# A change to a kernel

A Trainium2 kernel in raw Bass. Each change is traced through the code before it is run; then its result is given, and at the end why.

## The inputs

From the reference program:

~~~python
D_MODEL = 1024
BATCH = 1
SEQ = 256
DEPTH = 2
N_A = DEPTH // 2
N_B = DEPTH - N_A
H_A = 16
NOPE_A = 64
ROPE_A = 32
V_A = 64
Q_LORA = 768
KV_LORA = 256
WIDTH_A = H_A * V_A
QBLOCK = 128
H_B = 16
HD_B = 64
WIDTH_B = H_B * HD_B
MOBA_BLOCK = 256
MOBA_TOPK = 3
QCHUNK = 8
THETA = 10000.0
LN_EPS = 1e-5
RMS_EPS = 1e-6
ALPHA = (2 * DEPTH) ** 0.25
BETA = (8 * DEPTH) ** (-0.25)
DEPTH_2 = 1
EPS = 1e-6
GRID_W = 64
D_MIX = D_MODEL
GLA_HEADS = 4
GLA_DK = 64
GLA_DV = 128
GLA_KEY_WIDTH = GLA_HEADS * GLA_DK
GLA_WIDTH = GLA_HEADS * GLA_DV
GLA_GATE_RANK = 16
GLA_GATE_NORM = 16.0
GLA_CHUNK = 64
ATT_HEADS = 8
ATT_KV_HEADS = 2
ATT_HEAD_DIM = 64
ATT_WIDTH = ATT_HEADS * ATT_HEAD_DIM
ATT_KV_WIDTH = ATT_KV_HEADS * ATT_HEAD_DIM
Q_BLOCK = 128
ROPE_THETA = 10000.0
N_GROUPS = 8
EXPERTS_PER_GROUP = 8
N_EXPERTS = N_GROUPS * EXPERTS_PER_GROUP
TOP_K = 2
D_EXPERT = 512
MOE_BLOCK = 128
D_IN = 2336
_drawn_inputs = setup_inputs
def setup_inputs(seed=0):
    out = dict(first_inputs(seed))
    for name, value in second_inputs(seed + 1).items():
        if name != "x":
            out[name + "_2"] = value
    return out
def setup_inputs(seed=0):
    import zlib
    import numpy as np
    out = dict(_drawn_inputs(seed))
    spreads = {}
    factors = {'mla_q_norm': 8.0,
     'mla_kv_norm': 8.0,
     'gla_up_fwd_bias_2': 3.324,
     'gla_up_bwd_bias_2': 2.951,
     'gla_out_gain_2': 6.815,
     'q_norm_gain_2': 3.028,
     'k_norm_gain_2': 4.171,
     'att_out_gain_2': 3.177,
     'norm2_gain_2': 2.891,
     'b_group_2': 6.954,
     'b_expert_2': 8.0,
     'final_gain_2': 2.834}
    for name, (base, spread) in spreads.items():
        noise = np.random.default_rng([zlib.crc32(name.encode()), seed]).standard_normal(out[name].shape)
        drawn = base * np.exp(spread * noise) if base else spread * noise
        out[name] = __import__('jax').numpy.asarray(drawn.astype(out[name].dtype))
    for name, factor in factors.items():
        out[name] = (out[name] * factor).astype(out[name].dtype)
    return out
~~~

## The kernel

This version passes the check below. Parts that the changes do not touch are left out, as marked.

~~~python
from contextlib import ExitStack
import numpy as np
import concourse.bass as bass
from concourse import mybir
ALU = mybir.AluOpType
ACT = mybir.ActivationFunctionType
AX = mybir.AxisListType
F32 = mybir.dt.float32
F32R = mybir.dt.float32r
BF16 = mybir.dt.bfloat16
I32 = mybir.dt.int32
P = 128
D = 1024
SEQ = 256
TILES = SEQ // P
KD = D // P
# ... lines 17 to 34 left out
SLOTS = 32
GROUP = 4
ROUNDS = NE // GROUP
PASSES = SEQ // SLOTS
BIG = 1e30
RING = 6
FRONT = 4
FRONT_SLOT = (4, 0, 2, 3)
SLOT = 4096
LAG = 2
BLOCKS = (
# ... lines 46 to 69 left out
JOB = {job: n for n, job in enumerate(JOBS)}
def block_of(job):
    name, b, _ = job
    first = min(i for i, x in enumerate(BLOCKS) if x[0] == name)
    if (name, b) == ("moba_w_kv", 3):
        return first + 7
    return first if name == "mla_w_ukv" else first + b
LAST_JOB = [max(n for n, job in enumerate(JOBS) if block_of(job) == b) for b in range(len(BLOCKS))]
# ... lines 78 to 93 left out
for _n, (_name, _w) in enumerate((("mla", 4), ("ln0t0", 1), ("ln0t1", 1), ("ln1t0", 1), ("ln1t1", 1),
# ... lines 95 to 102 left out
def shape_constants():
# ... lines 104 to 121 left out
    src, dst = i[:, None], i[None, :]
# ... lines 123 to 125 left out
    out = {
# ... lines 127 to 136 left out
        "iota": np.tile(np.arange(1, SLOTS + 1), (P, 1)),
# ... lines 138 to 146 left out
def build(nc, t):
    where, const_cols = const_layout()
    with ExitStack() as ctx:
# ... lines 150 to 153 left out
        bank = [ctx.enter_context(nc.psum_tensor(f"bank{i}", [P, 512], F32)) for i in range(8)]
# ... lines 155 to 167 left out
        ring = sb("ring", [P, RING, SLOT])
        ring_lo = shared("ring_lo", [P, RING, SLOT], ring_at)
        consts = sb("consts", [P, const_cols])
        res = sb("res", [P, TILES, D])
# ... lines 172 to 174 left out
        expert_area = nc.alloc_sbuf_tensor_at("expert_area", [P, KD * SEQ], F32, offset=xt_at)
# ... lines 176 to 179 left out
        gate = within_spare("gate", [P, TILES, D], 0)
# ... lines 181 to 184 left out
        pair_probs_t = [within_spare(f"pair_probs_t{n}", [P, 512], at) for n, at in enumerate((3072, 3584, SLOT + 2752, SLOT + 3264))]
        latent_row = within_spare("latent_row", [P, D], 3072)
# ... lines 187 to 194 left out
        wide = sb("wide", [P, TILES, D])
        mixed_lo = shared("mixed_lo", [P, TILES, D], wide_at)
        val_at = aligned()
        val = sb("val", [P, TILES, D])
        stage_at = aligned()
        stage = sb("stage", [P, 4, 512])
        early_down = nc.alloc_sbuf_tensor_at("early_down", [P, SLOT], F32, offset=val_at)
# ... lines 202 to 208 left out
        values_hi = [shared(f"values_hi{n}", [P, SLOT // 2], at) for n, at in enumerate((qk_at, val_at))]
        stage_hi = [shared(f"stage_hi{n}", [P, SLOT // 2], at) for n, at in enumerate((qk_at + 4 * 6144, stage_at))]
        latents_hi = [shared(f"latents_hi{n}", [P, SLOT // 2], at) for n, at in enumerate((wide_at, spare_at + 8192))]
# ... lines 212 to 241 left out
        q_in = qk[:, 4608:5632].rearrange("p (d a s) -> p d a s", d=2, a=2)
        k_out = qk[:, 5632:6656].rearrange("p (t d n) -> p t d n", t=2, d=2)
        gla_t = qk[:, 6656:7680].rearrange("p (c s) -> p c s", c=4)
        z_t = qk[:, 7680:7936]
        gla_qk = stage[:, 0:2, :]
        decay = stage[:, 2:4, :]
        state = stage.rearrange("p n (a e) -> p n a e", a=2)
        state_b = val[:, :, 512:1024].rearrange("p t (a e) -> p t a e", a=2)
        att_q = gate[:, :, 512:1024]
        key_rows = wide[:, :, 0:320]
        k_padded = gate[:, :, 512:1024]
        group_probs_t = [probs_t.rearrange("p a b -> p (a b)"), tmp[:, 0, 0:512]]
        up_w = probs[0:33, 2:4, :].rearrange("p a b -> p (a b)")
        masked = wide[:, :, 512:1024]
        masked_back = tmp[:, :, 0:512]
        final_row = tmp[:, 1, :]
        extra = qk.rearrange("p (m n) -> p m n", m=2)
        picked = expert_area[:, 0:1024].rearrange("p (c s) -> p c s", c=KD)
        weighted = expert_area[:, 1280:1536].rearrange("p (t s) -> p t s", t=2)
        back = expert_area[:, 1536:1792]
        picked_pairs = expert_area[:, 0:1024].rearrange("p (c s) -> p c s", c=2 * KD)
# ... lines 263 to 273 stand in the diff
        top1, best1, top1_negative, top2, best2, ratio = (small[:, a:a + 2] for a in (168, 170, 172, 174, 176, 178))
        share, share1, share2 = (small[:, a:a + 2] for a in (180, 182, 184))
        logits = small[:, 0:2 * (NG + NE)].rearrange("p (t n) -> p t n", t=TILES)
        routing = tmp[:, 0, :].rearrange("p (t n) -> p t n", t=TILES)
        g_work, g_low = routing[:, :, 0:NG], routing[:, :, NG:2 * NG]
        work1, hot1, second, work2, chosen, part2 = (routing[:, :, a:a + NE] for a in (16, 80, 144, 208, 272, 336))
        q_scale = small[:, 192:194]
        logit_bank = bank[6:8]
        ranks_in = [bank[6][:, P:P + NE], bank[2][:, 0:NE]]
        counts_in = bank[3][:, 0:NE]
        routed = wide.rearrange("p t (c k) -> p t c k", c=KD)
        last_weighted = tmp[:, 0, 0:4 * P].rearrange("p (e t s) -> p e t s", e=2, t=TILES)
        last_back = tmp[:, 0, 4 * P:8 * P]
        first_stream = tmp[:, 1, :].rearrange("p (c s) -> p c s", c=KD)
        last_out = [weighted.rearrange("p t s -> p (t s)"), onehot.rearrange("p t s -> p (t s)")]
        final_sum = [[bank[4], bank[5]], [bank[6], bank[7]]]
        final_gain = early_down[0:1, 0:D]
        idle_bank = bank[1]
        hidden_in = bank[2][:, 0:2 * P]
        hidden_pair_in = [hidden_in, bank[0][:, 0:2 * P]]
        first_set = ring[:, 0:4, :].rearrange("p (m k) n -> p m (k n)", m=2)
        weight_sets = [first_set, second_set]
        back_in, down_in = bank[3][:, 0:2 * P], bank[3][:, 2 * P:4 * P]
# ... lines 297 to 378 left out
        gate_up_landed = [sem(f"gate_up_landed{i}") for i in range(2)]
        down_landed = [sem(f"down_landed{i}") for i in range(2)]
# ... lines 381 to 386 left out
        silu_done = sem("silu_done")
        hidden_ready = sem("hidden_ready")
        hidden_t_ready = sem("hidden_t_ready")
        down_in_psum = sem("down_in_psum")
# ... lines 391 to 463 left out
        def piece_of(b, piece):
            size = BLOCKS[b][1] // 2 * BLOCKS[b][3]
            k = 2 * SPLIT.index(b) + piece + 4
            if BLOCKS[b][0] == "mla_w_ukv":
                at = slice(1024 * piece, 1024 * piece + 1024)
                w, lo = (a[:, slot_of(b), :].rearrange("p (c n) -> p c n", c=2)[:, :, at] for a in (ring, ring_lo))
                return k, w, lo, hi_of(b, piece).rearrange("p (c n) -> p c n", c=2)
            at = slice(size * piece, size * (piece + 1))
            return k, ring[:, slot_of(b), at], ring_lo[:, slot_of(b), at], hi_of(b, piece)
        def quarter_of(i, b=0):
            at = slice(1024 * i, 1024 * i + 1024)
            return ring[:, slot_of(b), at], ring_lo[:, slot_of(b), at], ring_lo[:, (5, 1)[b], at]
# ... lines 476 to 492 left out
        def _(sp):
# ... lines 494 to 496 left out
            for i in range(4):
                if i < 3:
                    part = (slice(0, 256), slice(256, 512), slice(512, D))[i]
# ... lines 500 to 502 left out
            def load_small():
                for at, src in ((slice(0, Q_LORA), t["mla_q_norm"]), (slice(Q_LORA, D), t["mla_kv_norm"])):
# ... lines 505 to 528 left out
            for b, (name, kc, first, n) in enumerate(BLOCKS):
# ... lines 530 to 534 left out
                src = (w if name == "moba_w_kv" else w[0])[:, first:first + n].rearrange("(c p) n -> p c n", p=P)
                dst = ring[:, slot_of(b), 0:kc * n].rearrange("p (c n) -> p c n", c=kc)
                sp.dma_start(dst, src).then_inc(block_landed[b % FRONT], 16)
                if b == 13:
                    load_router()
                if b == 2:
                    load_small()
                    sp.dma_start(consts[:, P:], t["consts"][:, P:]).then_inc(consts_landed, 16)
            def gate_or_up(name, e, dst, signal):
                src = t[name][0, bass.ds(e, 1)].rearrange("e (p c) f -> p (e c f)", c=KD)
                sp.dma_start(dst, src).then_inc(signal, 16)
            def down(e, dst, signal):
                src = t["w_down_2"][0, bass.ds(e, 1)].rearrange("e (p k) n -> p (e k n)", k=4)
                sp.dma_start(dst, src).then_inc(signal, 16)
            def load_expert(e, parity, gate_up_free, down_free):
                gate_up_free()
                for k, name in enumerate(("w_gate_2", "w_up_2")):
                    gate_or_up(name, e, ring[:, 2 * parity + k, :], gate_up_landed[parity])
                down_free()
                down(e, ring[:, 4 + parity, :], down_landed[parity])
            def load_pair(e, q, frees):
                for name, k, free in (("w_gate_2", 0, frees[0]), ("w_up_2", 1, frees[1])):
# ... lines 557 to 565 stand in the diff
                return lambda: sp.wait_ge(hidden_in_psum, count)
            def down_taken(count):
                return lambda: sp.wait_ge(down_in_psum, count)
            def load_further_experts(first, rounds, before=0):
                with sp.Fori(0, rounds) as r:
                    for i in range(GROUP):
                        taken = before + first + GROUP * r + (GROUP - 1 + i)
                        load_expert(GROUP * r + (first + GROUP + i), i % 2, hidden_taken(taken), down_taken(taken))
            def load_further_pairs(first, rounds):
                with sp.Fori(0, rounds) as r:
# ... lines 576 to 583 stand in the diff
                hidden_taken(e - 1)()
                for half in range(2):
                    at = slice(4 * half, 4 * half + 4)
                    for k, name in enumerate(("w_gate_2", "w_up_2")):
                        src = t[name][0, e].rearrange("(p c) f -> p c f", c=KD)
                        sp.dma_start(gate_up[:, k, at], src[:, at]).then_inc(last_gate_up_landed[half], 16)
                down_taken(e - 1)()
                src = t["w_down_2"][0, e].rearrange("(p k) n -> p (k n)", k=4)
                for n, ks in enumerate(LAST_DOWN):
                    at = slice(D * ks[0], D * (ks[-1] + 1))
                    sp.dma_start(ring[:, 5, at], src[:, at]).then_inc(last_down_landed[n], 16)
            def load_late_down(n):
                if n == 0:
                    sp.wait_ge(logits_in_psum, 1)
                if n % 2:
                    sp.wait_ge(res_kept, n + 1)
                    sp.wait_ge(routed_ready, n // 2 + 1)
                if n == 2:
                    sp.wait_ge(gates_ready, 1)
                src = t["w_down_2"][0, 3].rearrange("(p k) n -> p k n", k=4)
                sp.dma_start(late_down[n], src[:, n, :]).then_inc(first_down_landed[3], 16)
            def load_first_experts():
                projected("w_in_2", 3)
                gate_or_up("w_gate_2", 0, ring[:, 0, :], first_gate_up_landed[0])
                projected("w_in_2", 4)
                down(0, ring[:, 2, :], first_down_landed[0])
                sp.wait_ge(decay_in_psum, 2)
                sp.wait_ge(gqa_ready, 2)
                gate_or_up("w_up_2", 3, spare[:, 1, :], first_gate_up_landed[3])
                sp.wait_ge(gla_intra, 2)
                down(2, early_down[:], first_down_landed[2])
                gate_or_up("w_up_2", 1, extra[:, 1, :], first_gate_up_landed[1])
                sp.wait_ge(scores_in_psum, UNIT0["g"] + UNITS_G)
                gate_or_up("w_gate_2", 1, extra[:, 0, :], first_gate_up_landed[1])
                sp.wait_ge(gla_gated, 2)
                sp.wait_ge(out_in_psum, OUT0["g"] + TILES)
                gate_or_up("w_gate_2", 3, spare[:, 0, :], first_gate_up_landed[3])
                projected("w_out_2", 0)
                down(1, ring[:, 5, :], first_down_landed[1])
                gate_or_up("w_gate_2", 2, ring[:, 3, :], first_gate_up_landed[2])
                load_late_down(0)
                projected("w_out_2", 1)
                gate_or_up("w_up_2", 0, ring[:, 1, :], first_gate_up_landed[0])
                gate_or_up("w_up_2", 2, ring[:, 4, :], first_gate_up_landed[2])
# ... lines 628 to 630 left out
            for part in range(4):
                if part < 3:
                    sp.wait_ge(first_part_used, part + 1)
                else:
                    hidden_taken(1)()
                at = slice(1024 * part, 1024 * part + 1024)
                for k, name in enumerate(("w_gate_2", "w_up_2")):
                    sp.dma_start(ring[:, k, at], t[name][0, 4].rearrange("(p c) f -> p (c f)", c=KD)[:, at]).then_inc(
                        second_gate_up_landed[0], 16)
                if part == 2:
                    load_late_down(2)
            down_taken(1)()
            down(5, ring[:, 2, :], second_down_landed[1])
            hidden_taken(2)()
            for k, name in enumerate(("w_gate_2", "w_up_2")):
                gate_or_up(name, 6, extra[:, k, :], second_gate_up_landed[2])
            down_taken(2)()
            down(4, ring[:, 5, :], second_down_landed[0])
            hidden_taken(3)()
            for k, name in enumerate(("w_gate_2", "w_up_2")):
                gate_or_up(name, 5, ring[:, 3 + k, :], second_gate_up_landed[1])
            down_taken(3)()
            down(6, early_down[:], second_down_landed[2])
            hidden_taken(4)()
            for k, name in enumerate(("w_gate_2", "w_up_2")):
                gate_or_up(name, 7, spare[:, k, :], second_gate_up_landed[3])
            down_taken(5)()
            down(7, ring[:, 5, :], second_down_landed[3])
# ... lines 659 to 670 stand in the diff
            most = sp.value_load(largest[0:1, 0:1], min_val=0, max_val=SEQ)
            with sp.If(most > SLOTS):
                with sp.Fori(1, PASSES) as p:
                    for e in range(GROUP):
                        load_expert(e, e % 2, hidden_taken(NE * p + (e - 1)), down_taken(NE * p + (e - 1)))
                    load_further_experts(0, ROUNDS - 1, NE * p)
            for n, (tile, at) in enumerate(((0, 0), (0, 512), (1, 512))):
                half = slice(at, at + 512)
                sp.wait_ge(out_ready, n + 1)
                sp.dma_start(t["out"][0, tile * P:(tile + 1) * P, half], wide[:, tile, half]).then_inc(out_stored, 16)
            sp.wait_ge(out_stored, 16 * 4)
        @block.gpsimd
        def _(pool):
            def scale_gla_heads(r, n):
                pool.wait_ge(rsqrt_done, n + 1)
                for tile in range(TILES):
                    o = wide[:, tile, 0:512]
                    o3 = o.rearrange("p (h d) -> p h d", h=4)
                    nc.gpsimd.tensor_tensor(o3, o3, r[:, 4 * tile:4 * tile + 4].rearrange(
                        "p (h a) -> p h a", a=1).to_broadcast([P, 4, GDV]), ALU.mult).then_inc(gla_normed, 1)
# ... lines 691 to 707 left out
            def queries_in():
# ... lines 709 to 711 left out
                for n, (tile, way) in enumerate([(i, j) for i in range(TILES) for j in range(2)]):
# ... lines 713 to 733 left out
        def _(act):
# ... lines 735 to 774 left out
            def split_hi(b, piece, chunks=range(4)):
                k, w, _, hi = piece_of(b, piece)
                if piece == 0 and chunks[0] == 0:
# ... lines 778 to 783 left out
                else:
                    n, first_gain = BLOCKS[b][3], WEIGHT_GAIN[BLOCKS[b][0]] + 4 * piece
                    for c in chunks:
                        gain = gain_cols[:, first_gain + c:first_gain + c + 1]
                        last = nc.scalar.mul(hi[:, n * c:n * c + n], w[:, n * c:n * c + n], gain)
                if chunks[-1] == 3:
# ... lines 790 to 840 left out
            for n, job in enumerate([("mla_w_uq", b, tile) for b in range(4) for tile in range(TILES)]):
# ... lines 842 to 852 left out
            for n, job in enumerate([("mla_w_ukv", b, tile) for b in range(4) for tile in range(TILES)]):
# ... lines 854 to 882 left out
            def softmax_pairs(kind):
                for p in range(PAIRS):
                    if kind == "b" and 12 <= p < 14:
                        for chunks in (range(2), range(2, 4)):
                            split_hi(block_of(("w_in_2", 0, 0)), p - 12, chunks)
# ... lines 888 to 947 left out
            for n, (b, tile) in enumerate([(b, tile) for b in range(2) for tile in range(TILES)]):
# ... lines 949 to 973 left out
            for k, (w, b) in enumerate((("gla_up_fwd_2", "gla_up_fwd_bias_2"), ("gla_up_bwd_2", "gla_up_bwd_bias_2"))):
# ... lines 975 to 1045 left out
            for tile in range(TILES):
                act.wait_ge(proj_in_sbuf, JOB["w_out_2", 1, tile] + 1)
                squares(res[:, tile, :], 186 + tile, unused).then_inc(sumsq_done, 1)
# ... lines 1049 to 1059 left out
            def silu_gate(n, i, of=0):
                act.wait_ge(hidden_in_psum, GROUP * n + (i + 1))
                nc.scalar.activation(act_g_pair[of], hidden_pair_in[of][:, 0:P], ACT.Silu).then_inc(silu_done, 1)
            def drain_down(n, i):
                act.wait_ge(down_in_psum, GROUP * n + (i + 1))
                nc.scalar.copy(expert_out[SLOTS * i:SLOTS * i + SLOTS, 0:256], down_in[0:32, :])
                nc.scalar.copy(expert_out[SLOTS * i:SLOTS * i + SLOTS, 256:512],
                               down_in[32:64, :]).then_inc(down_drained_act, 1)
# ... lines 1068 to 1073 left out
            with act.Fori(2, ROUNDS - 1) as r:
                for q in range(2):
                    for parity in range(2):
                        silu_gate(r, 2 * q + parity, parity)
                    for parity in range(2):
                        drain_down(r, 2 * q + parity)
# ... lines 1080 to 1082 left out
            for i in range(GROUP):
# ... lines 1084 to 1086 left out
                else:
                    act.wait_ge(down_in_psum, NE - GROUP + i + 1)
                    nc.scalar.copy(last_out[i - 2][0:64, :], down_in[0:64, :]).then_inc(down_drained_act, 1)
            with act.If(most > SLOTS):
# ... lines 1091 to 1093 left out
            for tile in range(TILES):
# ... lines 1095 to 1097 left out
                for half in range(2):
                    k = 2 * tile + half
                    last = nc.scalar.activation(expert_area[:, 512 * k:512 * k + 512], final_sum[tile][half][:],
# ... lines 1101 to 1108 left out
        def _(dve):
# ... lines 1110 to 1146 left out
            def split_lo(b, pieces=(0, 1), chunks=range(4)):
                for piece in pieces:
# ... lines 1149 to 1151 left out
                    if BLOCKS[b][0] not in WEIGHT_GAIN:
                        if len(chunks) < 4:
                            at = slice(n * chunks[0], n * (chunks[-1] + 1))
                            w, lo, hi = w[:, at], lo[:, at], hi[:, at]
                        last = nc.vector.tensor_tensor(lo, w, hi.bitcast(F32), ALU.subtract)
                    else:
                        first_gain = WEIGHT_GAIN[BLOCKS[b][0]] + 4 * piece
                        for c in chunks:
# ... lines 1160 to 1163 left out
                    if chunks[-1] == 3:
                        last.then_inc(split_ready, 1)
            def mix_lo(tile):
                for half in range(2):
                    n = tr[0]
                    dve.wait_ge(x_hi_drained, 16 + 2 * tile + half + 1)
                    chunks = slice(4 * half, 4 * half + 4)
                    dst = mixed_lo[:, tile, 512 * half:512 * half + 512].rearrange("p (c s) -> p c s", s=P)
                    nc.vector.tensor_tensor(dst, tr_bank[n % 2][:].rearrange("p (c s) -> p c s", s=P),
                                            xt_hi[:, chunks, tile * P:tile * P + P].bitcast(F32),
# ... lines 1174 to 1218 left out
            for tile in range(TILES):
                if tile == 0:
                    dve.wait_ge(latent_row_landed, 32)
                for n, at in enumerate((slice(0, Q_LORA), slice(Q_LORA, D))):
# ... lines 1223 to 1342 left out
            def attention_pairs(kind, beside=(), first=0):
                for step in range(PAIRS + 2):
                    if first <= step < PAIRS:
# ... lines 1346 to 1385 left out
            attention_pairs("a", first=2)
            def ask_norm1(tile):
                rs, column = f"norm1t{tile}", 18 + tile
                dve.wait_ge(sumsq_done, 2 + tile + 1)
                ask(rs, nc.vector.tensor_scalar(variances(rs), small[:, column:column + 1], 1 / D, RMS_EPS,
# ... lines 1391 to 1414 left out
            def output_side(layer, name, first, second):
# ... lines 1416 to 1420 left out
                first()
# ... lines 1422 to 1533 left out
            for tile in range(TILES):
                at = slice(HD * tile, HD * tile + HD)
                for x, heads, first, k in ((att_q[:, tile, :], QH, 0, 0), (att_kv[:, tile, 0:128], KVH, QH, 2)):
                    x3 = x.rearrange("p (h d) -> p h d", h=heads)
                    link(nc.vector.tensor_tensor(x3, x3, r[:, 10 * tile + first:10 * tile + first + heads].rearrange(
# ... lines 1539 to 1545 left out
            for n, (tile, way) in enumerate([(i, j) for i in range(TILES) for j in range(2)]):
# ... lines 1547 to 1614 left out
            def first_out_lo(*chunks):
                return lambda: split_lo(first_out, (1,), chunks)
# ... lines 1617 to 1635 left out
            def ask_norm2(tile):
                dve.wait_ge(sumsq_done, 4 + tile + 1)
                ask(f"norm2t{tile}", nc.vector.tensor_scalar(variances(f"norm2t{tile}"), small[:, 186 + tile:187 + tile],
                                                             1 / D, RMS_EPS, ALU.mult, ALU.add))
# ... lines 1640 to 1676 left out
            def onehot_of(r, tile):
                nc.vector.tensor_tensor(
                    onehot[:, tile, :].rearrange("p (e s) -> p e s", e=GROUP),
                    const("iota").rearrange("p (e s) -> p e s", e=1).to_broadcast([P, GROUP, SLOTS]),
                    rank[:, tile, bass.ds(GROUP * r, GROUP)].rearrange("p (e s) -> p e s", s=1).to_broadcast(
                        [P, GROUP, SLOTS]), ALU.is_equal).then_inc(onehot_ready, 1)
# ... lines 1683 to 1698 left out
            onehot_of(0, 1)
            def onehots(r):
                for tile in range(TILES):
                    onehot_of(r, tile)
            def weights(r, n):
                dve.wait_ge(onehot_ready, 3 * n + 2)
                for tile in range(TILES):
                    last = nc.vector.tensor_tensor(
                        weighted[:, tile, :].rearrange("p (e s) -> p e s", e=GROUP),
                        onehot[:, tile, :].rearrange("p (e s) -> p e s", e=GROUP),
                        gates[:, tile, bass.ds(GROUP * r, GROUP)].rearrange("p (e s) -> p e s", s=1).to_broadcast(
                            [P, GROUP, SLOTS]), ALU.mult)
                last.then_inc(onehot_ready, 1)
            def take_picked(n):
                for half in range(2):
                    dve.wait_ge(picked_in_psum, 2 * n + (half + 1))
                    gains = pick_gain[:, 4 * half:4 * half + 4].rearrange("p (c a) -> p c a", a=1)
                    nc.vector.tensor_tensor(picked[:, 4 * half:4 * half + 4, :],
                                            bank[half][:].rearrange("p (c s) -> p c s", c=4),
                                            gains.to_broadcast([P, 4, P]), ALU.mult).then_inc(picked_ready, 1)
# ... lines 1719 to 1732 stand in the diff
                nc.vector.tensor_copy(expert_out[SLOTS * i:SLOTS * i + SLOTS, 768:1024],
                                      down_in[96:128, :]).then_inc(down_drained_dve, 1)
            def expert_round(r, n, following=True, taken=False):
                if not taken:
                    weights(r, n)
                    take_picked(n)
                if following:
                    dve.wait_ge(onehot_ready, 3 * n + 3)
                    onehots(r + 1)
                take_back(n)
                for i in range(GROUP):
                    hidden_of(GROUP * n + i)
                    drain_down(n, i)
            def take_picked_pairs(n):
                for half in range(2):
                    dve.wait_ge(picked_in_psum, 2 * n + (half + 1))
                    gains = pair_gain[:, 8 * half:8 * half + 8].rearrange("p (c a) -> p c a", a=1)
                    nc.vector.tensor_tensor(picked_pairs[:, 8 * half:8 * half + 8, :],
                                            bank[half][:].rearrange("p (c s) -> p c s", c=8),
                                            gains.to_broadcast([P, 8, 64]), ALU.mult).then_inc(picked_ready, 1)
            def paired_round(r):
                weights(r, r)
                take_picked_pairs(r)
                dve.wait_ge(onehot_ready, 3 * r + 3)
                onehots(r + 1)
# ... lines 1758 to 1764 stand in the diff
                weights(n, n)
                dve.wait_ge(onehot_ready, 3 * n + 3)
                for e in range(2):
                    slots = slice(P - SLOTS * (2 - e), P - SLOTS * (1 - e))
                    for tile in range(TILES):
                        last = nc.vector.tensor_copy(
                            last_weighted[:, e, tile, :].rearrange("p (j s) -> p j s", j=4),
                            weighted[:, tile, slots].rearrange("p (j s) -> p j s", j=1).to_broadcast([P, 4, SLOTS]))
                last.then_inc(last_weighted_ready, 1)
                take_picked(n)
                take_back(n)
                for i in range(GROUP):
                    hidden_of(GROUP * n + i)
                    if i == 0:
                        dve.wait_ge(last_back_in_psum, 1)
                        nc.vector.tensor_copy(last_back, bank[0][:]).then_inc(last_back_ready, 1)
                    if i < 2:
                        drain_down(n, i)
                        dve.wait_ge(row_in_psum, i + 1)
                        nc.vector.tensor_copy(final_row[:, 512 * i:512 * i + 512], idle_bank[:]).then_inc(row_ready, 1)
                    else:
                        dve.wait_ge(down_in_psum, GROUP * n + i + 1)
                        nc.vector.tensor_copy(last_out[i - 2][64:P, :], down_in[64:P, :]).then_inc(down_drained_dve, 1)
            take_picked(0)
            dve.wait_ge(total_in_psum, 1)
            link(nc.vector.tensor_reduce(small[:, 190:191], counts_in, AX.X, ALU.max))
            nc.vector.tensor_copy(largest[:], small[:, 190:191]).then_inc(routing_ready, 1)
            dve.wait_ge(gates_exp, 2)
            link(nc.vector.scalar_tensor_tensor(share, ratio, 1.0, g_sum, ALU.add, ALU.mult))
            link(nc.vector.reciprocal(share1, share))
            link(nc.vector.tensor_tensor(share2, share1, ratio, ALU.mult))
            for tile in range(TILES):
                at = slice(tile, tile + 1)
                last = nc.vector.tensor_scalar(part2[:, tile, :], work2[:, tile, :], best2[:, at], share2[:, at],
                                               ALU.is_equal, ALU.mult)
            link(last)
            for tile in range(TILES):
                last = nc.vector.scalar_tensor_tensor(gates[:, tile, :], hot1[:, tile, :], share1[:, tile:tile + 1],
                                                      part2[:, tile, :], ALU.mult, ALU.add)
            last.then_inc(gates_ready, 1)
            dve.wait_ge(gates_ready, 1)
# ... lines 1806 to 1811 stand in the diff
            most = dve.value_load(largest[0:1, 0:1], min_val=0, max_val=SEQ)
            last_round(ROUNDS - 1)
            with dve.If(most > SLOTS):
                dve.wait_ge(final_in_psum, TILES)
                with dve.Fori(1, PASSES) as p:
                    dve.wait_ge(onehot_ready, 3 * ROUNDS * p)
                    nc.vector.tensor_scalar(rank[:], rank[:], -float(SLOTS), None, ALU.add).then_inc(rank_moved, 1)
                    dve.wait_ge(rank_moved, p)
                    onehots(0)
                    with dve.Fori(0, ROUNDS - 1) as r:
                        expert_round(r, ROUNDS * p + r)
                    expert_round(ROUNDS - 1, ROUNDS * p + (ROUNDS - 1), False)
                dve.wait_ge(sum_in_psum, ALL_SUMS)
            def ask_final(tile):
                dve.wait_ge(final_squared, tile + 1)
                a = 144 + 2 * tile
                link(nc.vector.tensor_tensor(small[:, 148 + tile:149 + tile], small[:, a:a + 1], small[:, a + 1:a + 2],
                                             ALU.add))
                ask(f"finalt{tile}", nc.vector.tensor_scalar(variances(f"finalt{tile}"), small[:, 148 + tile:149 + tile],
                                                             1 / D, RMS_EPS, ALU.mult, ALU.add))
            dve.wait_ge(row_ready, 2)
# ... lines 1833 to 1850 left out
        def _(pe):
            tr = [0]
            def transposes(blocks):
# ... lines 1854 to 1856 left out
                for i, x in enumerate(blocks):
# ... lines 1858 to 1863 left out
            def project_piece(job, piece, chunks=range(4)):
# ... lines 1865 to 1875 left out
                if piece == 0 and chunks[0] == 0:
                    pe.wait_ge(proj_in_sbuf, n - 1)
                for c in chunks[:per]:
# ... lines 1879 to 1883 left out
                    for n, (x, w) in enumerate(((x_hi[at], hi), (x_hi[at], lo), (whole_lo, hi))):
                        last = nc.tensor.matmul(dst, x, w[:, c, :], start=(piece == 0 and c == 0 and n == 0),
                                                stop=(piece == 1 and c == per - 1 and n == 2))
                if piece == 1 and chunks[-1] == 3:
# ... lines 1888 to 1928 left out
            def attention_pairs(kind, score, values, beside, first=0):
# ... lines 1930 to 1944 left out
                for step in range(PAIRS + 3):
                    if first <= step < PAIRS:
# ... lines 1947 to 2131 left out
            for i, n in enumerate((0, 2, 1, 3)):
# ... lines 2133 to 2231 left out
            for tile in range(TILES):
                for h in range(GH):
                    pair, odd = h // 2, h % 2
                    rows = slice(GDK * odd, GDK * odd + GDK)
                    for j in range(2):
                        chunk = 2 * tile + j
                        ways = [(0, chunk - 1)] * (chunk > 0) + [(1, NCHUNK - 2 - chunk)] * (chunk < NCHUNK - 1)
                        for k, (way, step) in enumerate(ways):
# ... lines 2240 to 2262 left out
            def router(tile, chunks):
                xt_ready()
                turned = xt[:, :, 0:P] if tile else first_stream
                for c in chunks:
                    last = nc.tensor.matmul(logit_bank[tile][:, 0:NG + NE], turned[:, c, :], router_w[:, c, :],
# ... lines 2268 to 2332 left out
                        last = nc.tensor.matmul(bank[c // 4][:, P * (c % 4):P * (c % 4) + P],
                                                routed[:, tile, c, :], onehot[:, tile, :], start=(tile == 0),
                                                stop=(tile == TILES - 1))
                    if c % 4 == 3:
                        last.then_inc(picked_in_psum, 1)
            def turn_weights(n):
                pe.wait_ge(onehot_ready, 3 * n + 3)
                for tile in range(TILES):
                    last = nc.tensor.transpose(back_in[:, P * tile:P * tile + P], weighted[:, tile, :], ident)
                last.then_inc(back_in_psum, 1)
            def gate_and_up(i, gate_up, chunks, released=False):
                both = gate_up.rearrange("p m (c j q) -> p m c j q", c=KD, j=4)
                for c in chunks:
                    for j in range(4):
                        last = nc.tensor.matmul(hidden_in[SLOTS * j:SLOTS * j + SLOTS, :],
                                                picked[:, c, SLOTS * i:SLOTS * i + SLOTS],
                                                both[:, :, c, j, :], start=(c == 0), stop=(c == KD - 1))
                    if c == KD - 1:
                        last.then_inc(hidden_in_psum, 1)
                    elif released and c % 2:
# ... lines 2353 to 2367 stand in the diff
            def gate_up_of(n, i):
                if n == 0:
                    return (ring[:, 0:2, :], extra, ring[:, 3:5, :], spare)[i]
                if n == 1 and i >= 2:
                    return (extra, spare)[i - 2]
                if n == 1:
                    return ring[:, 3 * (i % 2):3 * (i % 2) + 2, :]
                return ring[:, 2 * (i % 2):2 * (i % 2) + 2, :]
            def down_of(n, i):
                if n == 0:
                    return (ring[:, 2, :], ring[:, 5, :], early_down, late_down)[i]
                if n == 1:
                    return (ring[:, 5, :], ring[:, 2, :], early_down, ring[:, 5, :])[i]
                return ring[:, 4 + i % 2, :]
            def expert(n, i, fixed=None, unsignalled=0):
                x = GROUP * n + i
                gate_up, down_w = gate_up_of(fixed, i), down_of(fixed, i)
                if fixed == 0:
                    pe.wait_ge(first_gate_up_landed[i], 32)
                elif fixed == 1:
                    pe.wait_ge(second_gate_up_landed[i], 32 if i else 128)
                else:
                    pe.wait_ge(gate_up_landed[i % 2], 64 * (n - (ROUNDS - 1)) + (32 * (ROUNDS - 3) + 32 * (i // 2) + 32
                                                                           - 32 * unsignalled * (i % 2)))
                if i == 0:
                    for half in range(2):
                        pe.wait_ge(picked_ready, 2 * n + half + 1)
                        gate_and_up(i, gate_up, range(4 * half, 4 * half + 4), fixed == 0)
                    turn_weights(n)
                else:
                    gate_and_up(i, gate_up, range(KD))
# ... lines 2399 to 2403 left out
                else:
                    pe.wait_ge(down_landed[i % 2], 32 * (n - 2) + (16 * (i // 2) + 16 - 16 * unsignalled * (i % 2)))
                if i:
                    down_drained(x)
                down(down_w, range(4))
# ... lines 2409 to 2416 left out
            def pick_pairs(n):
# ... lines 2418 to 2420 left out
                for c in range(2 * KD):
                    for tile in range(TILES):
                        for parity in range(2):
                            last = nc.tensor.matmul(
                                bank[c // 8][64 * parity:64 * parity + 64, 64 * (c % 8):64 * (c % 8) + 64],
                                rows[:, tile, c % 8, :, c // 8], slots[:, tile, :, parity, :], start=(tile == 0),
# ... lines 2427 to 2429 left out
            def pair_gate_up(q):
                both = weight_sets[q].rearrange("p m (c j n) -> p m c j n", c=2 * KD, j=4)
                for c in range(2 * KD):
                    for parity in range(2):
                        rows = slice(64 * parity, 64 * parity + 64)
                        for j in range(4):
                            last = nc.tensor.matmul(hidden_pair_in[parity][SLOTS * j:SLOTS * j + SLOTS, :],
                                                    picked_pairs[rows, c, SLOTS * q:SLOTS * q + SLOTS],
                                                    both[rows, :, c, j, :], start=(c == 0), stop=(c == 2 * KD - 1))
                        if c == 2 * KD - 1:
                            last.then_inc(hidden_in_psum, 1)
            def paired_round(n):
                pick_pairs(n)
                for q in range(2):
                    pe.wait_ge(gate_up_landed[q], 32 * (n - 2) + 32)
                    if q == 0:
                        pe.wait_ge(picked_ready, 2 * n + 2)
                    nc.tensor.matmul(bank[2][0:SLOTS, 4 * P - SLOTS:4 * P], ident[:, 0:SLOTS], ident[:, 0:SLOTS],
                                     start=True, stop=True)
                    pair_gate_up(q)
                    if q == 0:
                        turn_weights(n)
# ... lines 2452 to 2461 stand in the diff
                    pick_first(1)
                else:
                    pick_tokens(n)
                for i in range(GROUP):
                    expert(n, i, fixed, unsignalled)
                sum_round(n)
            def spread_row(half):
                nc.tensor.matmul(idle_bank[:], const("ones")[0:1, :], final_gain[:, 512 * half:512 * half + 512],
                                 start=True, stop=True).then_inc(row_in_psum, 1)
            def stay_awake(n):
                pairs = consts[:, 0:2 * P].bitcast(BF16)
                for _ in range(n):
                    nc.tensor.matmul(idle_bank[:], pairs[:, 0:P], pairs, start=True, stop=True)
            def last_round(n):
                pick_tokens(n)
                expert(n, 0)
                pe.wait_ge(last_weighted_ready, 1)
                for e in range(2):
                    for tile in range(TILES):
                        k = TILES * e + tile
# ... lines 2482 to 2488 left out
                rows = slice(0, SLOTS * 2)
# ... lines 2490 to 2497 left out
                def packed_sums(e):
                    pe.wait_ge(last_back_ready, 1)
                    down_drained(GROUP * n + e + 3)
                    for turn in range(2):
                        pe.wait_ge(final_begun, 2 * e + turn + 1)
                        for tile, j in ((0, turn), (0, 2 + turn), (1, 1 - turn), (1, 3 - turn)):
                            rows = slice(SLOTS * j, SLOTS * j + SLOTS)
# ... lines 2505 to 2515 left out
                for half in range(2):
                    pe.wait_ge(last_gate_up_landed[half], 32)
                    gate_and_up(i, ring[:, 2:4, :], range(4 * half, 4 * half + 4))
# ... lines 2519 to 2521 left out
                for landed_down, ks in zip(last_down_landed, LAST_DOWN):
                    pe.wait_ge(landed_down, 16)
                    down(ring[:, 5, :], ks)
# ... lines 2525 to 2532 left out
            with pe.If(most > SLOTS):
# ... lines 2534 to 2548 left out
~~~

## The check

Each version is built for the chip and then run in the instruction-level simulator with its race detector on. The run must end, and the outputs must be finite and agree with the reference within bounds. A version can fail by a data race, a semaphore race, a deadlock, NaN or inf, wrong values, a read of memory that it has not written, or a refusal by the build. The simulator fills memory that was never written with NaN and refuses most reads of bytes that still belong to an earlier tile. The race detector takes semaphore waits and drains, with what follows from them, as order. Queue order serves between TensorE's matmuls and transposes, except in the row-tile case below; on another engine it does not order a compute instruction's write after an earlier compute instruction's read, whatever the distance. It also counts as data races, when nothing orders them, two engines on one PSUM bank and 32-partition quadrant, reads included; two matmuls from different row tiles of one tiling mode into one bank and quadrant; and two Pool instructions in which different Q7 cores both read or both write the same 16 partitions, the cores being counted from each operand's start partition. A wait on an engine's compute instruction covers its earlier compute instructions. Most reads of SBUF or PSUM bytes last written under another tensor's name are refused, padding included.

## Change 1, to the kernel above

~~~diff
--- before.py
+++ after.py
@@ -263,11 +263,12 @@
         act_g = expert_area[:, 1792:1920]
         hidden = expert_area[:, 1920:2048]
         act_g_pair = [act_g, expert_area[:, 1024:1152]]
-        hidden_pair = [hidden, expert_area[:, 1152:1280]]
+        hidden_zeros = early_down[:, 2048:2560].rearrange("p (w n) -> p w n", w=2)
+        hidden_pair_t = early_down[:, 2560:3072].rearrange("p (w n) -> p w n", w=2)
+        down_pair = ring[:, 4:6, :].rearrange("p k n -> p (k n)")
         unused = consts[:, where["cum_fwd"][0]:where["iota"][0]]
         expert_out = unused[:, 0:1024]
         hidden_t = unused[:, 1024:1152]
-        hidden_t_pair = [hidden_t, unused[:, 1408:1536]]
         onehot = unused[:, 1152:1408].rearrange("p (t s) -> p t s", t=2)
         g_exp = small[:, 200:216].rearrange("p (t n) -> p t n", t=TILES)
         g_top, g_best, g_negative, g_sum = (small[:, a:a + 2] for a in (160, 162, 164, 166))
@@ -557,9 +558,10 @@
                     free()
                     src = t[name][0, bass.ds(e, 2)].rearrange("e (p c) f -> (e p) (c f)", c=2 * KD)
                     sp.dma_start(weight_sets[q][:, k, :], src).then_inc(gate_up_landed[q], 16)
+                frees[2]()
                 for parity in range(2):
-                    frees[2 + parity]()
-                    down(e + parity, ring[:, 4 + parity, :], down_landed[parity])
+                    src = t["w_down_2"][0, bass.ds(e + parity, 1)].rearrange("e (f k) n -> f (e k n)", k=2 * 4)
+                    sp.dma_start(down_pair[parity::2, :], src).then_inc(down_landed[parity], 16)
             def projected(name, b):
                 sp.wait_ge(proj_in_psum, JOB[name, b, TILES - 1] + 1)
             def hidden_taken(count):
@@ -576,8 +578,7 @@
                     for q in range(2):
                         e = GROUP * r + (first + 2 * q)
                         used = hidden_taken(GROUP * r + (first + 2 * q - 2))
-                        load_pair(e, q, (used, used, down_taken(GROUP * r + (first + 2 * q - 1)),
-                                         down_taken(GROUP * r + (first + 2 * q))))
+                        load_pair(e, q, (used, used, down_taken(e)))
             def load_last_expert():
                 e = NE - 1
                 gate_up = ring[:, 2:4, :].rearrange("p m (c f) -> p m c f", c=KD)
@@ -659,12 +660,17 @@
             def fifth_used():
                 hidden_taken(6)()
                 down_taken(6)()
-            load_pair(8, 0, (hidden_taken(5), fifth_used, hidden_taken(6), down_taken(8)))
-            load_pair(10, 1, (hidden_taken(8), hidden_taken(7), down_taken(9), down_taken(10)))
+            load_pair(8, 0, (hidden_taken(5), fifth_used, down_taken(8)))
+            load_pair(10, 1, (hidden_taken(8), hidden_taken(7), down_taken(10)))
             load_further_pairs(3 * GROUP, ROUNDS - 4)
             e = NE - GROUP
-            load_expert(e, 0, hidden_taken(e - 2), down_taken(e - 1))
-            load_expert(e + 1, 1, hidden_taken(e - 2), down_taken(e))
+            hidden_taken(e - 2)()
+            for i in range(2):
+                for k, name in enumerate(("w_gate_2", "w_up_2")):
+                    gate_or_up(name, e + i, ring[:, 2 * i + k, :], gate_up_landed[i])
+            down_taken(e)()
+            for i in range(2):
+                down(e + i, ring[:, 4 + i, :], down_landed[i])
             load_expert(e + 2, 0, hidden_taken(e + 1), down_taken(e + 1))
             load_last_expert()
             sp.wait_ge(routing_ready, 1)
@@ -1719,14 +1725,21 @@
             def take_back(n):
                 dve.wait_ge(back_in_psum, n + 1)
                 nc.vector.tensor_copy(back, back_in).then_inc(back_ready, 1)
-            def hidden_of(x, of=0):
+            def hidden_of_pair(x, of):
                 dve.wait_ge(silu_done, x + 1)
-                gate_up = [a.rearrange("p (q k) -> p k q", k=4)
+                gate_up = [a.rearrange("p (q k) -> p k q", k=8)
                            for a in (act_g_pair[of], hidden_pair_in[of][:, P:2 * P])]
-                nc.vector.tensor_tensor(hidden_pair[of].rearrange("p (k q) -> p k q", k=4), *gate_up,
-                                        ALU.mult).then_inc(hidden_ready, 1)
+                own = hidden_zeros[:, of, :].rearrange("p (k q e) -> p k q e", k=8, e=2)[:, :, :, of]
+                nc.vector.tensor_tensor(own, *gate_up, ALU.mult).then_inc(hidden_ready, 1)
                 dve.wait_ge(hidden_ready, x + 1)
-                nc.vector.transpose(hidden_t_pair[of], hidden_pair[of]).then_inc(hidden_t_ready, 1)
+                nc.vector.transpose(hidden_pair_t[:, of, :], hidden_zeros[:, of, :]).then_inc(hidden_t_ready, 1)
+            def hidden_of(x):
+                dve.wait_ge(silu_done, x + 1)
+                gate_up = [a.rearrange("p (q k) -> p k q", k=4) for a in (act_g, hidden_in[:, P:2 * P])]
+                nc.vector.tensor_tensor(hidden.rearrange("p (k q) -> p k q", k=4), *gate_up, ALU.mult).then_inc(
+                    hidden_ready, 1)
+                dve.wait_ge(hidden_ready, x + 1)
+                nc.vector.transpose(hidden_t, hidden).then_inc(hidden_t_ready, 1)
             def drain_down(n, i):
                 dve.wait_ge(down_in_psum, GROUP * n + i + 1)
                 nc.vector.tensor_copy(expert_out[SLOTS * i:SLOTS * i + SLOTS, 512:768], down_in[64:96, :])
@@ -1758,7 +1771,7 @@
                 take_back(r)
                 for q in range(2):
                     for parity in range(2):
-                        hidden_of(GROUP * r + (2 * q + parity), parity)
+                        hidden_of_pair(GROUP * r + (2 * q + parity), parity)
                     for parity in range(2):
                         drain_down(r, 2 * q + parity)
             def last_round(n):
@@ -1806,6 +1819,7 @@
             weights(0, 0)
             expert_round(0, 0, taken=True)
             expert_round(1, 1)
+            nc.vector.memset(hidden_zeros, 0.0)
             with dve.Fori(2, ROUNDS - 1) as r:
                 paired_round(r)
             dve.wait_ge(routing_ready, 1)
@@ -2353,15 +2367,23 @@
                         last.then_inc(first_part_used, 1)
             def hidden_turned(x):
                 pe.wait_ge(hidden_t_ready, x + 1)
-            def down(down_w, chunks, turned=hidden_t):
+            def down(down_w, chunks):
                 w = down_w if isinstance(down_w, list) else [down_w[:, D * k:D * k + D] for k in range(4)]
                 for k in chunks:
                     for j in range(4):
                         last = nc.tensor.matmul(down_in[SLOTS * j:SLOTS * j + SLOTS, :],
-                                                turned[:, SLOTS * k:SLOTS * k + SLOTS],
+                                                hidden_t[:, SLOTS * k:SLOTS * k + SLOTS],
                                                 w[k][:, 256 * j:256 * j + 256], start=(k == 0), stop=(k == 3))
                 if k == 3:
                     last.then_inc(down_in_psum, 1)
+            def down_of_pair(parity):
+                for k in range(8):
+                    for j in range(4):
+                        last = nc.tensor.matmul(down_in[SLOTS * j:SLOTS * j + SLOTS, :],
+                                                hidden_pair_t[:, parity, SLOTS * k:SLOTS * k + SLOTS],
+                                                down_pair[:, D * k + 256 * j:D * k + 256 * j + 256],
+                                                start=(k == 0), stop=(k == 7))
+                last.then_inc(down_in_psum, 1)
             def down_drained(x):
                 pe.wait_ge(down_drained_act, x)
                 pe.wait_ge(down_drained_dve, x)
@@ -2452,10 +2474,12 @@
                     for parity in range(2):
                         i = 2 * q + parity
                         hidden_turned(GROUP * n + i)
-                        pe.wait_ge(down_landed[parity], 32 * (n - 2) + (16 * q + 16))
+                        if parity == 0:
+                            for landed in down_landed:
+                                pe.wait_ge(landed, 32 * (n - 2) + (16 * q + 16))
                         if i:
                             down_drained(GROUP * n + i)
-                        down(ring[:, 4 + parity, :], range(4), hidden_t_pair[parity])
+                        down_of_pair(parity)
                 sum_round(n)
             def expert_round(n, fixed=None, unsignalled=0):
                 if fixed == 0:
~~~

### Trace

1. Hunks in order.
 - Views: `hidden_pair[1]` and `hidden_t_pair` go. `hidden_zeros` is `early_down` columns 2048 to 2559, `hidden_pair_t` columns 2560 to 3071, and `down_pair` is ring slots 4 and 5 as 8192 columns.
 - `load_pair`: one free instead of two. Each expert's down weights go to every second partition of `down_pair`, still on `down_landed[parity]`.
 - `load_further_pairs`: the down free is `down_taken(e)`.
 - SP tail: pairs 8 and 10 have three frees. Experts 60 and 61 are loaded as gates of both, then `down_taken(e)`, then both downs.
 - DVE: `hidden_of_pair` is new, `hidden_of` loses its parity, `paired_round` calls the new one, and a memset of `hidden_zeros` follows round 1.
 - PE: `down` loses `turned`, `down_of_pair` accumulates over 8 chunks, and both `down_landed` are awaited at parity 0.

2. Do hidden units and weight rows still meet? For a pair, `both` splits columns as `(c j n)`, so `hidden_pair_in[of][32j+s, n]` is unit 128j+n. With `k=8`, n = 8q+k and q runs 0 to 15. `own` places it at column 32k+2q+of. The 32x32 block transpose gives `hidden_pair_t[32j+2q+of, of, 32k+s]`. The DMA puts row 8f+k of expert `parity` on partition 2f+parity, at column 1024k. Unit 128j+8q+k has f = 16j+q, hence partition 32j+2q+parity. The two agree, and the other parity's partitions meet zeros.

3. Shapes. `own` is [128, 8, 16], as are both inputs, one in SBUF and one in PSUM. The source `"e (f k) n -> f (e k n)"` gives [64, 8192], and `down_pair[parity::2, :]` also has 64 partitions of 8192. Its partition step lies in dim 0, where the Trainium skill's DMA page takes the partition from. Each matmul has K=128, M=32, N=256 in half of bank 3, starting at k=0 and stopping at k=7. These are legal forms.

4. Who writes the zeros, and is the area free? Expert 6's down weights are in `early_down`, read by PE in round 1. DVE's `expert_round(1, 1)` ends with `dve.wait_ge(down_in_psum, GROUP * n + i + 1)` at 8, which covers expert 6's matmuls. The memset comes after that. It has no increment, but `weights(2, 2)` then increments `onehot_ready`, and `dve.wait_ge(onehot_ready, 3 * r + 3)` at 9 needs it: rounds 0 and 1 gave 6, `onehots(2)` gave 2, and `weights` gives the ninth. That wait covers the memset before the first `own` write. `final_gain` uses columns 0 to 1023 only. The zeros persist because plane 0 is rewritten at even columns only and plane 1 at odd ones.

5. Reuse of `hidden_zeros` and `hidden_pair_t`. The next write to plane `of` follows a silu of the next pair. That follows `pair_gate_up` of that pair, which PE issues after `hidden_turned` for both parities and after both downs. The transpose's read and PE's reads are therefore finished, through `hidden_t_ready`, then `hidden_in_psum`, then `silu_done`. The RAW between `own` and the transpose has `dve.wait_ge(hidden_ready, x + 1)`. Ordered.

6. Is `down_pair` free when overwritten? Pair 8: slot 4 last held expert 5's up weights and slot 5 expert 7's down. `down_taken(8)` follows both in PE order. Pair 10: `down_taken(10)` means experts 8 and 9 are done. In the loop, e = 12 waits 12, e = 34 waits 34, e = 58 waits 58, and each count includes both experts of the preceding pair. Experts 60 and 61 wait `down_taken(60)`, after 58 and 59. No bytes are overwritten early.

7. Can the single free deadlock? Pair 10's gates are issued before `down_taken(10)`, which needs only pair 8's gates and downs. The same holds at 58: `down_taken(58)` needs pair 56. At the tail, `down_taken(60)` needs pair 58's gates and downs, both already issued. It progresses.

8. `down_landed` counts. Round 2 waits 16 and 32, and round 14 waits 400 and 416 on each. Every new down DMA on a semaphore comes after `down_taken` of the pair that waited on the previous one, and PE awaits both at parity 0. One set of increments per wait.

9. `gate_up_landed` counts, by the same question. In the loop, `used` for e = 58 is `hidden_taken(56)`, so pair 54, the previous user of `gate_up_landed[1]`, has been consumed. Now the tail. After pair 58's gates are started on `gate_up_landed[1]`, SP passes `down_taken(58)`, starts the two downs, passes `hidden_taken(58)`, starts expert 60's gate and up on `gate_up_landed[0]`, then expert 61's on `gate_up_landed[1]`.

10. What do those waits say about pair 58? `hidden_taken(58)` is met by pair 56's `pair_gate_up(0)` in round 14. `down_taken(58)` is met by the downs of 56 and 57, the end of the q = 0 half. Only afterwards does PE reach `pe.wait_ge(gate_up_landed[q], 32 * (n - 2) + 32)` with q = 1, n = 14, which is 416. So SP may add expert 61's 32 while PE stands at that wait and pair 58's own 32 are still arriving. The base is 384, so 416 can be reached by 16 from pair 58 and 16 from expert 61.

11. Does queue order rescue it? The Trainium skill's DMA page says completion is not FIFO per issuing engine, and that two DMAs in flight sharing one semaphore let a wait pass before the earlier has landed. No. In the kernel before the change, `load_expert(e, 0, hidden_taken(e - 2), down_taken(e - 1))` stood before expert 61's gates. `down_taken(59)` needs expert 58's down, which PE issues after the 416 wait, so the increments were separated. The reordering drops that wait: `down_taken(e)` now stands behind the gates.

12. Neighbours. Expert 60's gates use semaphore 0, whose last user, pair 56, is proved consumed by `hidden_taken(58)`. Expert 61's bytes go to ring slots 2 and 3, free by the same wait, so this is no data race on the destination. Expert 62's gates follow `hidden_taken(61)`, and the further passes begin after later waits. The defect stays with `gate_up_landed[1]`.

13. Weighing. The values, the zeros, the buffer frees and the PSUM use hold on the printed lines. The remaining uncertainty is how the detector treats the interleaved partitions of the two down DMAs, which are disjoint, and whether it reports increments of two loads on one semaphore. The missing order holds whatever the timing. The forecast is a semaphore race on `gate_up_landed[1]`, between pair 58's and expert 61's gate and up loads, at PE's wait for 416.

Verdict before the run: it fails with a semaphore race (chance of passing: 13 in 100).

### Result

The version failed with a semaphore race.

~~~text
SemaphoreRace: PE (I-6154) waits for semaphore $202 gate_up_landed1 >= 416, which can be met by SP (I-279) (incremented it to 400), SP (I-281) (incremented it to 416) and also by SP (I-296) (incremented it to 432), SP (I-297) (incremented it to 448): on hardware the wait may pass after either.
~~~

## Trying a fix

Steps 9 and 10 found this: I-279 and I-281 (400, 416) are pair 58's loads, I-296 and I-297 (432, 448) expert 61's. The latter must follow PE's 416 wait. `hidden_taken(e)` before expert 61's gates supplies that; expert 60's gates can stay early.

~~~diff
--- before.py
+++ after.py
@@ -665,6 +665,6 @@
             load_further_pairs(3 * GROUP, ROUNDS - 4)
             e = NE - GROUP
-            hidden_taken(e - 2)()
             for i in range(2):
+                hidden_taken(e - 2 + 2 * i)()
                 for k, name in enumerate(("w_gate_2", "w_up_2")):
                     gate_or_up(name, e + i, ring[:, 2 * i + k, :], gate_up_landed[i])
~~~

For i = 1 SP waits for 60 on `hidden_in_psum`. PE makes the increments to 59 and 60 only after its 416 wait, so both new increments are ordered behind it. Reaching 60 needs pair 58's gates and the downs of pair 56, all issued earlier, so no deadlock is added. No count changes. The remaining risk is a second fault hidden so far, such as the interleaved down loads or the persistent zeros, both of which check out in the printed code. Chance of passing: 86 in 100.

The patched version passed the check.

The patch cures the fault in simulation, not run on a chip. The cause's "must follow PE's 416 wait" is too strict: following pair 58's own increments would also do. A count of 59 would already order expert 61's loads, so 60 asks slightly more. Given up is expert 61's gate loading beside pair 58's gate and up matmuls; the rest of the change stays. The printed code shows no second place to mend.

## Why change 1 failed

Rule: an increment that a `>=` wait did not count is safe for that wait if ordered after the wait, or after the increments that the wait counted. SP had neither order for expert 61's gates. Before the change `down_taken(e - 1)` gave the first. The Trainium skill's DMA page says completion is not FIFO per issuing engine, so on a chip the wait could pass before pair 58's weights have landed; this version was not run there.

The trace in hindsight. The forecast of the trace was right. Steps 9 to 11 decided it and hold: they asked what the two waits before expert 61's gates prove about pair 58, and found nothing past PE's wait. The base also recounts: rounds 2 to 13 give 12 times 32 = 384. The message settles step 13's doubt whether the detector reports two loads on one semaphore. The patched version keeps the interleaved down DMAs and passes, which settles the other doubt for the check, and agrees with the steps on layout, zeros and buffer frees, in simulation only.

To carry over. When a change reorders DMA loads that share a semaphore, list the waits the issuing engine passes before each new load that the consumer's wait for the previous load on that semaphore does not count, and check that one of them follows that wait, or the previous load's own completion. A wait showing the destination is free need not show this.
